# A change to a kernel

A Trainium2 kernel in raw Bass. Each change is traced through the code before it is run; then its result is given, and at the end why.

## The inputs

From the reference program:

~~~python
D_MODEL = 2048
BATCH = 1
SEQ = 512
DEPTH = 1
GRID_W = 64
CTX_LEN = 256
DIFF_HEADS = 8
DIFF_HALF = 64
DIFF_VDIM = 2 * DIFF_HALF
DIFF_W = DIFF_HEADS * DIFF_VDIM
MLSTM_HEADS = 8
MLSTM_DHEAD = 128
ML_W = MLSTM_HEADS * MLSTM_DHEAD
MLSTM_CONV = 5
MLSTM_CHUNK = 64
N_GATES = 4
MIX_W = DIFF_W + ML_W
IN_SPLITS = (DIFF_W, 2 * DIFF_W, 3 * DIFF_W, 3 * DIFF_W + 2 * ML_W,
             3 * DIFF_W + 3 * ML_W, 3 * DIFF_W + 4 * ML_W)
IN_COLS = 3 * DIFF_W + 4 * ML_W + N_GATES * MLSTM_HEADS
Q_BLOCK = 128
ROPE_BASE = 10000.0
PEER_HEADS = 8
PEER_NKEYS = 128
PEER_EXPERTS = PEER_NKEYS * PEER_NKEYS
PEER_DQ = 256
PEER_TOPK = 16
PEER_TOKEN_BLOCK = 128
DEEPNORM_ALPHA = (2.0 * DEPTH) ** 0.25
DEEPNORM_BETA = (8.0 * DEPTH) ** -0.25
LN_EPS = 1e-5
RMS_EPS = 1e-6
kernel_name = 'hybrid_diffattn_mlstm_peer_dit'
_drawn_inputs = setup_inputs
def setup_inputs(seed: int = 0) -> dict:
    key = jax.random.key(seed)
    ks = jax.random.split(key, 26)
    f32 = jnp.float32
    D, L, H = D_MODEL, DEPTH, MLSTM_HEADS
    def nrm(k, shape, s):
        return s * jax.random.normal(k, shape, f32)
    fgate_bias = jnp.linspace(3.0, 6.0, H, dtype=f32)
    gate_b = jnp.stack([nrm(ks[10], (L, H), 0.1),
                        fgate_bias + nrm(ks[11], (L, H), 0.1),
                        nrm(ks[12], (L, H), 0.1),
                        fgate_bias + nrm(ks[13], (L, H), 0.1)], axis=1)
    return {
        'x': nrm(ks[0], (BATCH, SEQ, D), 1.0),
        'c': nrm(ks[1], (BATCH, D), 1.0),
        'ctx': nrm(ks[2], (BATCH, CTX_LEN, D), 1.0),
        'c_ctx': nrm(ks[3], (D,), 1.0),
        'w_ada': nrm(ks[4], (L, D, 6 * D), 0.5 * D ** -0.5),
        'b_ada': nrm(ks[5], (L, 6 * D), 0.02),
        'w_in': nrm(ks[6], (L, D, IN_COLS), D ** -0.5),
        'conv_w': nrm(ks[7], (L, MLSTM_CONV, 2 * ML_W), MLSTM_CONV ** -0.5),
        'conv_b': nrm(ks[8], (L, 2 * ML_W), 0.02),
        'gate_b': gate_b,
        'diff_lambda': nrm(ks[9], (L, 4, DIFF_HALF), 0.1),
        'diff_norm_g': 1.0 + nrm(ks[14], (L, DIFF_VDIM), 0.02),
        'mlstm_norm_g': 1.0 + nrm(ks[15], (L, MLSTM_DHEAD), 0.02),
        'w_out': nrm(ks[16], (L, MIX_W, D), DEEPNORM_BETA * MIX_W ** -0.5),
        'ln1_g': 1.0 + nrm(ks[17], (L, D), 0.02),
        'ln1_b': nrm(ks[18], (L, D), 0.02),
        'ln2_g': 1.0 + nrm(ks[19], (L, D), 0.02),
        'ln2_b': nrm(ks[20], (L, D), 0.02),
        'peer_wq': nrm(ks[21], (L, D, PEER_HEADS * PEER_DQ), D ** -0.5),
        'peer_keys': nrm(ks[22], (L, 2, PEER_HEADS, PEER_NKEYS, PEER_DQ // 2), (PEER_DQ // 2) ** -0.5),
        'peer_u': nrm(ks[23], (L, PEER_EXPERTS, D), D ** -0.5),
        'peer_v': nrm(ks[24], (L, PEER_EXPERTS, D), DEEPNORM_BETA * (PEER_HEADS * PEER_TOPK) ** -0.5),
    }
def setup_inputs(seed=0):
    import zlib
    import numpy as np
    out = dict(_drawn_inputs(seed))
    spreads = {}
    factors = {'ctx': 3.04,
     'b_ada': 5.445,
     'conv_w': 3.541,
     'conv_b': 8.0,
     'diff_lambda': 8.0,
     'diff_norm_g': 8.0,
     'mlstm_norm_g': 8.0,
     'ln1_g': 2.82,
     'ln1_b': 2.84,
     'ln2_g': 2.919,
     'ln2_b': 2.871,
     'peer_wq': 7.441,
     'peer_keys': 7.458,
     'peer_u': 8.0,
     'peer_v': 7.443}
    for name, (base, spread) in spreads.items():
        noise = np.random.default_rng([zlib.crc32(name.encode()), seed]).standard_normal(out[name].shape)
        drawn = base * np.exp(spread * noise) if base else spread * noise
        out[name] = jnp.asarray(drawn.astype(out[name].dtype))
    for name, factor in factors.items():
        out[name] = (out[name] * factor).astype(out[name].dtype)
    return out
~~~

## The kernel

This version passes the check below. Parts that the changes do not touch are left out, as marked.

~~~python
import numpy as np
from contextlib import ExitStack
import concourse.bass as bass
from concourse import mybir
P = 128
D = 2048
KT = D // P
SEQ, CTX = 512, 256
T = SEQ + CTX
LT, CT = SEQ // P, CTX // P
H = 8
HD = 128
HALF = 64
NGATES = 4
CONV = 5
PAD = CONV // 2
GRID_W = 64
TOPK = 16
# ... lines 19 to 24 left out
CHUNK = 512
# ... lines 26 to 32 stand in the diff
WBUF = 4
QUARTERS = H * NPROJ * 4
NEG = -3.0e38
DT = 3
# ... lines 37 to 41 left out
GC = 16
# ... lines 43 to 49 stand in the diff
    with ExitStack() as top:
        def sb(name, shape, dt=f32, ctx=top):
            return ctx.enter_context(nc.sbuf_tensor(name, shape, dt))
        at = {}
        def sb_at(name, shape, dt=f32, ctx=top):
            at[name] = -(-nc.sbuf_base // 32) * 32
            return sb(name, shape, dt, ctx)
        def over(name, under, shape, dt=f32, skip=0):
            return nc.alloc_sbuf_tensor_at(name, shape, dt, offset=at[under] + skip)
# ... lines 59 to 73 stand in the diff
        colv = sb("colv", [P, 20, H], ctx=phase_a)
        m0b = sb("m0b", [P, 2, H], ctx=phase_a)
        Mrow = sb("Mrow", [H, 2, SEQ], ctx=phase_a)
        s_small = sem("small_loaded")
# ... lines 78 to 102 left out
        with b1:
# ... lines 104 to 114 left out
            with nc.Block() as block:
# ... lines 116 to 122 stand in the diff
                    sp.dma_start(lam4[:].rearrange("p a d -> p (a d)"), lamv.partition_broadcast(P)).then_inc(s_small, 16)
                    sp.dma_start(wg[:], wgate.rearrange("(k p) g -> p k g", p=P)).then_inc(s_small, 16)
                    wv = wada.rearrange("(k p) n -> p k n", p=P)
                    sp.dma_start(wr[:, 0, :, :], wv[:, :, 0:CHUNK]).then_inc(s_wa[0], 16)
                    sp.dma_start(wr[:, 1, :, :], wv[:, :, CHUNK:2 * CHUNK]).then_inc(s_wa[1], 16)
                    sp.dma_start(hT[:, :, 0:SEQ], xT.rearrange("(k p) t -> p k t", p=P)).then_inc(s_x, 16)
                    sp.dma_start(hT[:, :, SEQ:T], cxT.rearrange("(k p) t -> p k t", p=P)).then_inc(s_x, 16)
                    wv4 = wada.rearrange("(k p) (n c) -> p k n c", p=P, c=CHUNK)
                    with sp.Fori(1, SH_CHUNKS // 2) as n:
                        for j in range(2):
                            sp.wait_ge(s_ada_pe, 2 * n + j - 1)
                            sp.dma_start(wr[:, j, :, :], wv4[:, :, 2 * n + j, :]).then_inc(s_wa[j], 16)
# ... lines 135 to 138 left out
                def _(act):
# ... lines 140 to 209 left out
        w_loaded = [sem(f"proj_weights_loaded{i}") for i in range(WBUF)]
        s_tab = sem("tables_loaded")
        pe_qtr, act_evac, pool_w = sem("proj_quarters_summed"), sem("proj_kept"), sem("proj_weights_split")
        ml_stored, at_stored = sem("ml_out_stored"), sem("at_out_stored")
        dve_conv, act_silu = sem("conv_done"), sem("conv_silu_done")
# ... lines 215 to 222 left out
        act_exp, dve_w, pe_t = sem("scores_exp"), sem("weights"), sem("weights_turned")
# ... lines 224 to 238 stand in the diff
            rawc = sb("rawc", [P, CTX + 2 * PAD], ctx=phase_a)
# ... lines 240 to 243 left out
            vaug = sb("vaug", [P, LT + CT, HD + 2], ctx=phase_a)
            kw = sb("kw", [P, 2, CT, HD], ctx=phase_a)
            onesH = sb("onesH", [H, P], ctx=phase_a)
            C0 = sb("C0", [P, 2, HD + 1], ctx=phase_a)
# ... lines 248 to 254 stand in the diff
            gE = over("gE", "G", [H, 2, T], skip=24 * T)
            ones8 = over("ones8", "G", [H, T], skip=32 * T)
# ... lines 257 to 276 left out
            nm = sb("nm", [P, 2], ctx=phase_a)
# ... lines 278 to 283 stand in the diff
            TILE = {k: i for i, k in enumerate(MLK + DFK)}
# ... lines 285 to 290 stand in the diff
                    for g, dst in enumerate((gI[:, 0, :], gF[:, 0, :], gI[:, 1, :], gF[:, 1, :])):
                        sp.dma_start(dst, gts_dram[g * H:(g + 1) * H, :]).then_inc(s_gate_mv, 16)
                    sp.dma_start(rp[:].rearrange("p a t -> p (a t)"), rope).then_inc(s_tab, 16)
                    sp.dma_start(cw[:].rearrange("p a t -> p (a t)"), convw).then_inc(s_tab, 16)
                    sp.dma_start(cb[:], convb).then_inc(s_tab, 16)
                    for b in range(WBUF):
                        sp.dma_start(WR[:, b, :, :], wseq[b]).then_inc(w_loaded[b], 16)
                    def weights(r):
# ... lines 299 to 310 stand in the diff
                    def half(h, kind, j):
                        tile = TILE[kind]
# ... lines 313 to 317 left out
                        for q in (2 * j, 2 * j + 1):
                            pe.wait_ge(pool_w, 4 * NPROJ * h + 4 * tile + q + 1)
# ... lines 320 to 351 left out
                    def st(h, t):
# ... lines 353 to 357 left out
                    def nsum(h, t):
# ... lines 359 to 365 left out
                        bank = 5 if t % 2 == 0 else 3
# ... lines 367 to 373 stand in the diff
                        pe.wait_ge(dve_hn, h + 1)
# ... lines 375 to 396 left out
                    def turn(h, q):
                        pe.wait_ge(dve_w, 4 * h + q + 1)
                        if q == 0:
                            pe.wait_ge(act_v, h + 1)
                        else:
                            pe.wait_ge(dve_pn, 4 * h + q)
# ... lines 403 to 410 stand in the diff
                    def outT(h):
                        pe.wait_ge(dve_an, h + 1)
                        for t in range(LT):
                            last = pe.transpose(PS[:, 6, t * P:(t + 1) * P], on[:, t, :], ident)
                        last.then_inc(pe_o, 1)
# ... lines 416 to 420 left out
                    def stage_b(h, proj):
# ... lines 422 to 432 left out
                        if proj: half(g, "mv", 1)
                        pv(h, 1)
# ... lines 435 to 441 stand in the diff
                        half(0, kind, 1)
# ... lines 443 to 458 left out
                def _(act):
# ... lines 460 to 525 left out
                    def exps(h, q):
                        act.wait_ge(dve_max, 4 * h + q + 1)
                        for a in range(2):
                            act.activation(E[:, a, 0:SEQ], PS[:, 3 + a, :], ACT.Exp, scale=HALF ** -0.5, bias=nm[:, a:a + 1],
                                           accum_out=Z[:, 0, a:a + 1])
                            last = act.activation(E[:, a, SEQ:T], PS[:, 5, a * CTX:(a + 1) * CTX], ACT.Exp, scale=HALF ** -0.5,
                                                  bias=nm[:, a:a + 1], accum_out=Z[:, 1, a:a + 1])
# ... lines 533 to 539 left out
                    def stage_b(h, proj):
# ... lines 541 to 552 left out
                        exps(h, 3)
# ... lines 554 to 559 stand in the diff
                    act.drain()
                    act.activation(gE[:], gE[:], ACT.Ln, bias=1.0).then_inc(s_lf1, 1)
# ... lines 562 to 570 left out
                    act.wait_ge(ml_stored, 16 * H + 1)
                    act.wait_ge(at_stored, 16 * H + 1)
                @block.gpsimd
                def _(pool):
                    def mask(h, t):
                        pool.wait_ge(act_d, 4 * h + t + 1)
                        pool.sem_inc(s_passed)
                        for d, sign in ((0, 1), (1, -1)):
                            blk = DM[:, t % 2, d, t * P:(t + 1) * P]
                            last = pool.affine_select(out=blk, in_=blk, pattern=[[sign, P]], compare_op=ALU.is_ge, fill=0.0,
                                                      base=0, channel_multiplier=-sign)
# ... lines 582 to 609 left out
                def _(dve):
# ... lines 611 to 623 left out
                    def ctx_keys(h):
                        dve.tensor_scalar(Mh[:].rearrange("p d t -> p (d t)"), Mrow[:].rearrange("p d t -> p (d t)"),
                                          ident[0:H, bass.ds(h, 1)], None, ALU.mult)
                        dve.wait_ge(pe_m1, h + 1)
                        dve.tensor_copy(vaug[:, LT:LT + CT, 0:HD], PS[:, 7, 0:CTX].rearrange("p (t c) -> p t c", c=HD))
                        for d in range(2):
                            for t in range(CT):
                                last = dve.tensor_scalar(kw[:, d, t, :], PS[:, 7, (2 + t) * P:(3 + t) * P],
                                                         colv[:, 16 + d * CT + t, bass.ds(h, 1)], HD ** -0.5, ALU.mult, ALU.mult)
                        last.then_inc(dve_m1, 1)
                    def decayed_queries(h):
                        dve.wait_ge(act_g, h + 1)
                        for d in range(2):
                            last = dve.tensor_tensor(G[:, d, :], G[:, d, :], mq[:], ALU.mult)
                        last.then_inc(dve_qg, 1)
                    def decayed_scores(h, t):
                        dve.wait_ge(pool_d, 4 * h + t + 1)
# ... lines 641 to 647 stand in the diff
                        dve.scalar_tensor_tensor(sqd[:], src, 1.0, src, ALU.mult, ALU.mult, accum_out=o)
# ... lines 649 to 651 left out
                    def divide(h, t):
# ... lines 653 to 689 left out
                    def maxima(h, q):
                        dve.wait_ge(pe_s, 4 * h + q + 1)
                        dve.tensor_reduce(mx[:, 0:2], PS[:, 3:5, :], AX.X, ALU.max)
                        dve.tensor_reduce(mx[:, 2:4], PS[:, 5, :].rearrange("p (a c) -> p a c", a=2), AX.X, ALU.max)
                        dve.drain()
                        dve.tensor_tensor(nm[:], mx[:, 0:2], mx[:, 2:4], ALU.max)
                        dve.drain()
                        dve.tensor_scalar(nm[:], nm[:], -HALF ** -0.5, None, ALU.mult).then_inc(dve_max, 1)
                    def weights(h, q):
                        dve.wait_ge(act_exp, 4 * h + q + 1)
                        dve.tensor_tensor(rz[:], Z[:, 0, :], Z[:, 1, :], ALU.add)
                        dve.drain()
                        dve.reciprocal(rz[:], rz[:])
                        dve.drain()
                        dve.tensor_tensor(rz[:, 1:2], rz[:, 1:2], neglam[:], ALU.mult)
                        if q:
                            dve.wait_ge(pe_t, 4 * h + q)
                        dve.tensor_scalar(Wt[:], E[:, 0, :], rz[:, 0:1], None, ALU.mult)
                        dve.drain()
# ... lines 709 to 714 stand in the diff
                    def att_norm(h):
# ... lines 716 to 718 left out
                        dve.tensor_tensor(on[:], on[:], ss[:, 1, :].unsqueeze(2).to_broadcast([P, LT, HD]), ALU.mult).then_inc(dve_an, 1)
# ... lines 720 to 750 stand in the diff
                    dve.wait_ge(s_tab, 49)
# ... lines 752 to 790 left out
                    stage_a(H - 1)
                    stage_b(H - 1, False)
        sb_at("ring_place", [P, 2, KT, CHUNK])
        assert at["ring_place"] == at["hH"]
        mixT = sb_at("mixT", [P, KT, SEQ])
        x1 = sb_at("x1", [P, LT, D])
        x1_dram = nc.dram_tensor("x1_dram", (SEQ, D), f32, kind="Internal").ap()
        vecs = sb_at("vecs", [P, 4, D])
# ... lines 799 to 816 stand in the diff
        s_h2, s_hTpe, s_hTev = sem("peer_input"), sem("peer_input_turned"), sem("peer_input_turned_kept")
# ... lines 818 to 827 left out
        def row_stats(dve, tiles, sem_stat, sem_std, n):
            for t in tiles:
                dve.bn_aggr(mv2[:, t, :], st6[:, t, :, :].rearrange("p a b -> p (a b)"))
            ts = slice(tiles[0], tiles[-1] + 1)
            var = mv2[:, ts, 1:2].rearrange("p a b -> p (a b)")
            mean = mv2[:, ts, 0:1].rearrange("p a b -> p (a b)")
            dve.drain()
            dve.tensor_scalar(rsd[:, ts], var, LN_EPS, None, ALU.add).then_inc(sem_stat, 1)
            dve.wait_ge(sem_std, n)
            dve.reciprocal(rsd[:, ts], rsd[:, ts])
            dve.drain()
            return dve.scalar_tensor_tensor(nmr[:, ts], mean, -1.0, rsd[:, ts], ALU.mult, ALU.mult)
# ... lines 840 to 871 left out
        def dense_gelu(act, n):
            act.wait_ge(s_pa, GROUP * n + GROUP)
# ... lines 874 to 880 stand in the diff
            mixL = over("mixL", "mixT", [P, KT, SEQ], f32r)
# ... lines 882 to 888 stand in the diff
            pairT = over("pairT", "kys", [P, 3, DTOK], skip=4 * GROUP * DTOK)
            h2T = ring[:, 0, :, :]
# ... lines 891 to 917 left out
            keys2 = over("keys2", "kys", [P, 2, GC], skip=4 * GROUP * DTOK + 12 * DTOK)
            yg = carve(0, [P, LT, CHUNK], src=kys[:].rearrange("p a k -> p (a k)"))
# ... lines 920 to 948 stand in the diff
                        if t == 0:
                            sp.dma_start(kys[:].rearrange("p a k -> p (a k)"), keysT).then_inc(s_keys, 16)
                    for j in range(2):
                        sp.dma_start(wqb[:, j, :, :], wq[j]).then_inc(s_wq[j], 16)
                    with sp.Fori(1, PH) as n:
                        for j in range(2):
                            sp.wait_ge(s_qpe, 2 * n + j - 1)
                            sp.dma_start(wqb[:, j, :, :], wq[2 * n + j]).then_inc(s_wq[j], 16)
# ... lines 957 to 970 left out
                    for s in range(2):
# ... lines 972 to 990 stand in the diff
                                    tok, dst = slice(t * P, (t + 1) * P), PS[:, 4 * j + t, :]
                                    for i in range(OUK):
# ... lines 993 to 996 left out
                                last.then_inc(s_ope, 1)
# ... lines 998 to 1091 left out
                def _(act):
# ... lines 1093 to 1101 stand in the diff
                    with act.Fori(1, OUT_CHUNKS) as c:
                        for u in range(OUNITS):
                            out_high(c, u)
                    act.wait_ge(s_stat, 1)
                    act.activation(rsd[:], rsd[:], ACT.Sqrt).then_inc(s_std, 1)
                    def normalise(t):
                        act.activation(x1[:, t, :], x1[:, t, :], ACT.Identity, scale=rsd[:, t:t + 1], bias=nmr[:, t:t + 1]).then_inc(s_z, 1)
                    act.wait_ge(s_nmr, 1)
# ... lines 1110 to 1144 left out
                    with act.Fori(0, GROUNDS) as r:
                        for s in range(2):
                            act.wait_ge(s_gst[s], 16 * r + 1)
                            for c in range(2):
                                for b in range(2):
                                    act.wait_ge(s_gpe, 8 * r + 4 * s + 2 * c + b + 5)
                                    t0 = GC * c + 8 * b
                                    act.activation(GS[:, s, :, t0:t0 + 8], PS[:, 2 + 2 * b:4 + 2 * b, :].rearrange("p a (t i) -> p i (a t)", i=NKEYS),
                                                   ACT.Copy).then_inc(s_gev, 1)
                @block.vector
                def _(dve):
# ... lines 1156 to 1160 left out
                    for _ in range(2):
# ... lines 1162 to 1178 stand in the diff
                    dve.drain()
                    dve.tensor_tensor(vecs[:, 1, :], vecs[:, 1, :], tmp, ALU.add)
                    dve.tensor_tensor(vecs[:, 2, :], vecs[:, 2, :], lng[:, 0, :], ALU.mult)
                    dve.drain()
                    with dve.Fori(0, OUT_CHUNKS // 2) as n:
                        for j in range(2):
                            c = 2 * n + j
                            dve.wait_ge(s_ope, OUNITS * c + OUNITS)
# ... lines 1187 to 1189 left out
                            last.then_inc(s_cev, 1)
# ... lines 1191 to 1271 left out
        s_vh, s_vl = sem("v_high_parts"), sem("v_low_parts")
# ... lines 1273 to 1280 stand in the diff
            Vb = sb("Vb", [P, GROUP, D], ctx=b4)
            VL = over("VL", "ring_place", [P, GROUP, D], f32r, skip=8 * GROUP * D)
# ... lines 1283 to 1294 left out
            with nc.Block() as block:
                @block.sync
                def _(sp):
# ... lines 1298 to 1301 left out
                    def turn(n, more):
                        if more:
                            for j in range(GROUP):
                                sp.wait_ge(s_pa, GROUP * n + j + GROUP + 1)
                                u_block(sp, n + 2, j)
                        sp.wait_ge(s_m, n + 1)
                        g_block(n + 1)
                        for c in range(OUT_CHUNKS):
                            sp.wait_ge(s_po, NOUT * n + DT * (c + 1))
                            v_chunk(sp, n + 1, c)
# ... lines 1312 to 1344 left out
                    def turn(n, i, more):
                        v_rows(n, i, 0); v_rows(n, i, 1)
                        if more:
                            stage_in(n + 1, 1 - i)
                            u_rows(n + 1, 1 - i, 0); u_rows(n + 1, 1 - i, 1)
# ... lines 1350 to 1380 left out
                def _(act):
# ... lines 1382 to 1384 left out
                    def turn(n, more, last=False):
                        for c in range(OUT_CHUNKS):
                            v_high(n, c)
                        if more:
                            u_high(act, n + 2, 0)
                        act.wait_ge(s_act, n + 1)
                        act.activation(dots[:], dots[:], ACT.Gelu).then_inc(s_dgelu, 1)
                        if not last:
                            act.wait_ge(s_m, n + 1)
                            dense_gelu(act, n + 1)
                        if more:
                            u_high(act, n + 2, 1)
                    with act.Fori(0, NG - 2) as n:
# ... lines 1398 to 1407 stand in the diff
                        dve.wait_ge(s_vh, OUT_CHUNKS * n + c + 1)
# ... lines 1409 to 1418 left out
                    def add(n, o):
                        part = x1[:, o % DT, chunk[o // DT]]
# ... lines 1421 to 1456 left out
                    with dve.Fori(0, NG - 2) as n:
                        turn(n, True)
# ... lines 1459 to 1465 stand in the diff
                    for t in range(LT):
                        dve.tensor_tensor(x1[:, t, :], x1[:, t, :], vecs[:, 3, :], ALU.mult)
                        dve.drain()
                        dve.wait_ge(s_back[t], 16)
                        dve.scalar_tensor_tensor(h2[:, t, :], h2[:, t, :], ALPHA, x1[:, t, :], ALU.mult, ALU.add)
                        dve.drain()
# ... lines 1472 to 1478 stand in the diff
def constants():
    turn = np.zeros((P, P), np.float32)
# ... lines 1481 to 1486 left out
    iota = np.tile(np.arange(P, dtype=np.float32), (P, 1))
# ... lines 1488 to 1493 left out
    return np.concatenate([np.eye(P, dtype=np.float32), turn, iota], 1), rope
def kernel(x, c, ctx, c_ctx, w_ada, b_ada, w_in, conv_w, conv_b, gate_b, diff_lambda, diff_norm_g,
# ... lines 1496 to 1498 left out
    con = np.ascontiguousarray
    w_in = np.asarray(w_in)[0]
    b_ada = np.asarray(b_ada)[0]
    w = w_in[:, :NPROJ * H * HD].reshape(4, QK, P, NPROJ, H, HD)[:, :, :, [3, 4, 5, 6, 0, 1, 2]]
    consts, rope = constants()
# ... lines 1504 to 1510 stand in the diff
        "convb": con(np.asarray(conv_b)[0].reshape(2 * H, HD).T),
# ... lines 1512 to 1527 left out
~~~

## The check

Each version is built for the chip and then run in the instruction-level simulator with its race detector on. The run must end, and the outputs must be finite and agree with the reference within bounds. A version can fail by a data race, a semaphore race, a deadlock, NaN or inf, wrong values, a read of memory that it has not written, or a refusal by the build. The simulator fills memory that was never written with NaN and refuses most reads of bytes that still belong to an earlier tile.

## Change 1, to the kernel above

~~~diff
--- before.py
+++ after.py
@@ -26,7 +26,8 @@
 SH_CHUNKS = 2 * D // CHUNK
 OUK = 2
 OUNITS = KT // OUK
-REST_CHUNKS = 4 * D // CHUNK
+REST = 4 * D // CHUNK
+PIECES = 2 * KT
 OUT_CHUNKS = D // CHUNK
 NPROJ = 7
 QK = KT // 4
@@ -43,7 +44,7 @@
 GCHUNKS = DTOK // GT
 GROUNDS = GCHUNKS // 2
 assert (LT - DT) * NEXP == NG * GROUP
-def program(nc, xT, x, cxT, ccol, wada, bcol, brow, wseq, wgate, gbias, convw, convb, lamv, gcol,
+def program(nc, xT, x, cxT, ccol, wada, bcol, bcolr, wseq, wgate, gbias, convw, convb, lamv, gcol,
             wout, lnv, wq, keysT, peer_u, peer_v, peer_ut, consts, rope, out):
     f32, f32r, u32 = mybir.dt.float32, mybir.dt.float32r, mybir.dt.uint32
     ALU, ACT, AX = mybir.AluOpType, mybir.ActivationFunctionType, mybir.AxisListType
@@ -59,15 +60,15 @@
         def sem(name):
             return top.enter_context(nc.semaphore(name))
         PS = top.enter_context(nc.psum_tensor("PS", [P, 8, 512], f32))
-        cst = sb("cst", [P, 3 * P])
-        ident, rotm, iota = cst[:, 0:P], cst[:, P:2 * P], cst[:, 2 * P:3 * P]
-        iota16 = iota[:, 0:TOPK]
+        cst = sb("cst", [P, 2 * P])
+        ident, rotm = cst[:, 0:P], cst[:, P:2 * P]
         gates_dram = nc.dram_tensor("gates_dram", (GCHUNKS, P, NKEYS * GT), f32, kind="Internal").ap()
         s_passed = sem("gpsimd_waits_passed")
         silc = sb("silc", [P, 2, KT])
         neglam = sb("neglam", [P, 1])
         gains = sb("gains", [P, 2])
         mix_dram = nc.dram_tensor("mix_dram", (D, SEQ), f32, kind="Internal").ap()
+        vec_dram = nc.dram_tensor("vec_dram", (4, D), f32, kind="Internal").ap()
         phase_a = ExitStack()
         hH = sb_at("hH", [P, KT, T], f32r, ctx=phase_a)
         hL = sb("hL", [P, KT, T], f32r, ctx=phase_a)
@@ -116,7 +117,7 @@
                 @block.sync
                 def _(sp):
                     sp.dma_start(cc[:].rearrange("p a k -> p (a k)"), ccol).then_inc(s_small, 16)
-                    sp.dma_start(cst[:], consts).then_inc(s_small, 16)
+                    sp.dma_start(cst[:], consts[:, 0:2 * P]).then_inc(s_small, 16)
                     sp.dma_start(bc[:], bcol).then_inc(s_small, 16)
                     sp.dma_start(gb[:], gbias).then_inc(s_small, 16)
                     sp.dma_start(gains[:], gcol).then_inc(s_small, 16)
@@ -224,15 +225,25 @@
         act_wt, pe_p, dve_pn = sem("weights_kept"), sem("values_summed"), sem("attention_kept")
         dve_as, act_as, dve_an = sem("at_squares"), sem("at_rms"), sem("at_normed")
         pe_o, dve_dout = sem("at_out_turned"), sem("at_out_kept")
+        s_aw = [sem("ada_piece_loaded0"), sem("ada_piece_loaded1")]
+        s_aused = sem("ada_pieces_added")
+        s_acols, s_apT, s_arow = sem("ada_columns_ready"), sem("ada_columns_turned"), sem("ada_rows_kept_and_stored")
+        s_mix = [sem("mixer_output_loaded0"), sem("mixer_output_loaded1")]
+        s_o = [sem(f"out_unit_loaded{i}") for i in range(4)]
         ring = over("ring", "hH", [P, 2, KT, CHUNK])
-        s_wb = [sem("chunk_loaded0"), sem("chunk_loaded1")]
+        ov = wout.rearrange("(k p) (n c) -> p k n c", p=P, c=CHUNK)
+        oR = over("oR", "hH", [P, 4, OUK, CHUNK])
+        def out_unit(sp, c, u):
+            sp.dma_start(oR[:, u % 4, :, :], ov[:, u * OUK:(u + 1) * OUK, c, :]).then_inc(s_o[u % 4], 16)
+        def mix_rows(sp, i, k0, k1):
+            sp.dma_start(mixT[:, k0:k1, :], mix_dram.rearrange("(k p) t -> p k t", p=P)[:, k0:k1, :]).then_inc(s_mix[i], 16)
         with phase_a:
             WR = sb_at("WR", [P, WBUF, QK, P], ctx=phase_a)
             WL = over("WL", "WR", [P, WBUF, QK, P], f32r)
-            WH = sb("WH", [P, WBUF, QK, P], f32r, ctx=phase_a)
+            WH = sb_at("WH", [P, WBUF, QK, P], f32r, ctx=phase_a)
             mst = sb("mst", [P, 2, SEQ], ctx=phase_a)
             rp = sb("rp", [P, 2, SEQ], ctx=phase_a)
-            cw = sb("cw", [P, 2 * H, CONV], ctx=phase_a)
+            cw = sb_at("cw", [P, 2 * H, CONV], ctx=phase_a)
             cb = sb("cb", [P, 2 * H], ctx=phase_a)
             rawq = sb("rawq", [P, SEQ + 2 * PAD], ctx=phase_a)
             rawk = sb("rawk", [P, SEQ + 2 * PAD], ctx=phase_a)
@@ -248,7 +259,7 @@
             Mh = sb("Mh", [H, 2, SEQ], ctx=phase_a)
             G = sb_at("G", [P, 2, SEQ], ctx=phase_a)
             DM = sb("DM", [P, 2, 2, SEQ], ctx=phase_a)
-            SD = sb("SD", [P, 2, LT, SEQ], ctx=phase_a)
+            SD = sb("SD", [P, 2 * 10 * P], ctx=phase_a)
             gI = over("gI", "G", [H, 2, T])
             gF = over("gF", "G", [H, 2, T], skip=8 * T)
             gA = over("gA", "G", [H, 2, T], skip=16 * T)
@@ -278,6 +289,13 @@
             Z = sb("Z", [P, 2, 2], ctx=phase_a)
             rz = sb("rz", [P, 2], ctx=phase_a)
             on = sb("on", [P, LT, HD], ctx=phase_a)
+            AW = sb("AW", [P, 2, CHUNK], ctx=phase_a)
+            acc = sb("acc", [P, 2, CHUNK], ctx=phase_a)
+            colR = sb("colR", [P, 4 * REST], ctx=phase_a)
+            ones1 = sb("ones1", [P, 1], ctx=phase_a)
+            bcR = over("bcR", "cw", [P, 4 * REST])
+            rowR = over("rowR", "WH", [4 * REST, P])
+            mixT = over("mixT0", "hH", [P, KT, SEQ], skip=8 * KT * CHUNK)
             MLK, DFK = ("mq", "mk", "mv", "mo"), ("dq", "dk", "dv")
             HAS_CTX = {"mk", "mv", "dk", "dv"}
             BANK = {"mq": 0, "mk": 1, "mv": 0, "mo": 1, "dq": 0, "dk": 1, "dv": 0}
@@ -285,6 +303,9 @@
             CTXBANK = 2
             def spans(d, st):
                 return (st * P, SEQ) if d == 0 else (0, (st + 1) * P)
+            def sd(d, st, t0, t1):
+                base = 10 * P * d + P * (sum(LT - i for i in range(st)) - st if d == 0 else sum(i + 1 for i in range(st)))
+                return SD[:, base + t0:base + t1]
             with nc.Block() as block:
                 @block.sync
                 def _(sp):
@@ -299,12 +320,36 @@
                         for b in range(WBUF):
                             sp.wait_ge(pe_qtr, WBUF * r + b - WBUF + 1)
                             sp.dma_start(WR[:, b, :, :], wseq[WBUF * r + b]).then_inc(w_loaded[b], 16)
-                    with sp.Fori(1, QUARTERS // WBUF) as r:
+                    wv4 = wada.rearrange("(k p) (n c) -> p k n c", p=P, c=CHUNK)
+                    def ada_piece(h, i):
+                        sp.wait_ge(s_aused, PIECES * h + i + 1)
+                        sp.dma_start(AW[:, i % 2, :], wv4[:, i % KT, SH_CHUNKS + 2 * h + i // KT, :]).then_inc(s_aw[i % 2], 16)
+                    SPREAD = (0, 4, 7, 11, 17, 21, 26, 32)
+                    for r in range(1, 4):
                         weights(r)
-                    wv = wada.rearrange("(k p) (n c) -> p k n c", p=P, c=CHUNK)
+                    with sp.Fori(0, H - 1) as h:
+                        for r in range(NPROJ):
+                            weights(NPROJ * h + r + 4)
+                            for i in range(SPREAD[r], SPREAD[r + 1]):
+                                ada_piece(h, i)
+                    for r in range(3):
+                        weights(NPROJ * (H - 1) + r + 4)
+                        for i in range(SPREAD[r], SPREAD[r + 1]):
+                            ada_piece(H - 1, i)
+                    sp.wait_ge(dve_conv, 2 * H)
+                    sp.dma_start(bcR[:], bcolr).then_inc(s_tab, 16)
                     sp.wait_ge(pe_qtr, QUARTERS)
-                    for j in range(2):
-                        sp.dma_start(ring[:, j, :, :], wv[:, :, SH_CHUNKS + j, :]).then_inc(s_wb[j], 16)
+                    for i in range(SPREAD[3], PIECES):
+                        ada_piece(H - 1, i)
+                    sp.wait_ge(ml_stored, 16 * (H - 1) + 1)
+                    sp.wait_ge(at_stored, 16 * (H - 1) + 1)
+                    mix_rows(sp, 0, 0, H - 1)
+                    mix_rows(sp, 0, H, 2 * H - 1)
+                    for u in range(4):
+                        out_unit(sp, 0, u)
+                    sp.wait_ge(s_arow, 1)
+                    sp.dma_start(vec_dram.rearrange("a (q c) -> (a q) c", c=P), rowR[:]).then_inc(s_arow, 16)
+                    sp.wait_ge(s_arow, 1 + 16)
                 @block.tensor
                 def _(pe):
                     B = lambda i: PS[:, i, :]
@@ -367,7 +412,7 @@
                         for d in range(2):
                             o = PS[:, bank, 256 * d:256 * d + HD + 1]
                             for n, s in enumerate(range(0, t + 1) if d == 0 else range(t, LT)):
-                                pe.matmul(o, SD[:, d, s, t * P:(t + 1) * P], vaug[:, s, 0:HD + 1], start=(n == 0), stop=False)
+                                pe.matmul(o, sd(d, s, t * P, (t + 1) * P), vaug[:, s, 0:HD + 1], start=(n == 0), stop=False)
                             last = pe.matmul(o, G[:, d, t * P:(t + 1) * P], C0[:, d, :], start=False, stop=True)
                         last.then_inc(pe_n, 1)
                     def m5(h):
@@ -403,8 +448,14 @@
                         for t in range(LT + CT):
                             last = pe.transpose(PS[:, 6 + t // 4, (t % 4) * P:(t % 4 + 1) * P], Wt[:, t * P:(t + 1) * P], ident)
                         last.then_inc(pe_t, 1)
+                    def ada_columns(h, a):
+                        pe.wait_ge(s_aused, PIECES * h + KT * a + KT + 2)
+                        for q in range(CHUNK // P):
+                            pe.matmul(PS[:, 7, 384 + q:385 + q], acc[:, a, q * P:(q + 1) * P], ones1[:], start=True, stop=True)
                     def pv(h, q):
                         pe.wait_ge(act_wt, 4 * h + q + 1)
+                        if q in (0, LT - 1):
+                            ada_columns(h, q // (LT - 1))
                         for t in range(LT + CT):
                             last = pe.matmul(PS[:, 7, 256:384], WT[:, t, :], V[:, t, :], start=(t == 0), stop=(t == LT + CT - 1))
                         last.then_inc(pe_p, 1)
@@ -435,7 +486,11 @@
                         if proj: half(g, "mo", 0)
                         turn(h, 2); scores(h, 3)
                         if proj: half(g, "mo", 1)
-                        pv(h, 2); turn(h, 3); pv(h, 3); outT(h)
+                        pv(h, 2); turn(h, 3); pv(h, 3)
+                        if not proj:
+                            pe.wait_ge(s_acols, 1)
+                            pe.transpose(PS[0:4 * REST, 0, 0:P], colR[:], ident).then_inc(s_apT, 1)
+                        outT(h)
                     pe.wait_ge(s_tab, 48 + 1)
                     for kind in MLK:
                         half(0, kind, 0)
@@ -554,6 +609,9 @@
                         if proj: silu_k(g); keep_mo(g)
                         keep_wt(h, 3)
                         rms(1, dve_as, h + 1, act_as)
+                        if not proj:
+                            act.wait_ge(s_apT, 1)
+                            act.activation(rowR[:], PS[0:4 * REST, 0, 0:P], ACT.Copy).then_inc(s_arow, 1)
                         store(h, 1, at_stored)
                     act.wait_ge(s_abs, 1)
                     act.activation(gE[:], gE[:], ACT.Exp, scale=-1.0)
@@ -641,7 +699,7 @@
                         dve.wait_ge(pe_st, 4 * h + t + 1)
                         for d in range(2):
                             l0, l1 = spans(d, t)
-                            last = dve.scalar_tensor_tensor(SD[:, d, t, l0:l1], PS[:, 6 + t % 2, l0:l1], HD ** -0.5, DM[:, t % 2, d, l0:l1],
+                            last = dve.scalar_tensor_tensor(sd(d, t, l0, l1), PS[:, 6 + t % 2, l0:l1], HD ** -0.5, DM[:, t % 2, d, l0:l1],
                                                             ALU.mult, ALU.mult)
                         last.then_inc(dve_sd, 1)
                     def squares(o, src):
@@ -709,6 +767,8 @@
                         dve.scalar_tensor_tensor(Wt[:], E[:, 1, :], rz[:, 1:2], Wt[:], ALU.mult, ALU.add).then_inc(dve_w, 1)
                     def keep_att(h, q):
                         dve.wait_ge(pe_p, 4 * h + q + 1)
+                        if q in (0, LT - 1):
+                            dve.tensor_copy(colR[:, bass.ds(8 * h + 4 * (q // (LT - 1)), 4)], PS[:, 7, 384:388])
                         dve.tensor_copy(on[:, q, :], PS[:, 7, 256:384]).then_inc(dve_pn, 1)
                         dve.drain()
                         squares(ss[:, 1, q:q + 1], on[:, q, :])
@@ -720,31 +780,48 @@
                         dve.wait_ge(pe_o, h + 1)
                         dve.wait_ge(at_stored, 16 * h + 1)
                         dve.tensor_scalar(mst[:, 1, :], PS[:, 6, :], gains[:, 0:1], None, ALU.mult).then_inc(dve_dout, 1)
+                    def ada(h, a, k0, k1):
+                        for k in range(k0, k1):
+                            i = KT * a + k
+                            dve.drain()
+                            dve.wait_ge(s_aw[i % 2], 16 * (KT * h + i // 2) + 16)
+                            if k == 0:
+                                dve.tensor_scalar(acc[:, a, :], AW[:, i % 2, :], silc[:, 0, k:k + 1], None, ALU.mult).then_inc(s_aused, 1)
+                            else:
+                                dve.scalar_tensor_tensor(acc[:, a, :], AW[:, i % 2, :], silc[:, 0, k:k + 1], acc[:, a, :],
+                                                         ALU.mult, ALU.add).then_inc(s_aused, 1)
                     def stage_a(h):
-                        ctx_keys(h); decayed_queries(h)
+                        ctx_keys(h); ada(h, 0, 0, 2); decayed_queries(h); ada(h, 0, 2, 4)
                         for t in range(LT):
-                            decayed_scores(h, t)
+                            decayed_scores(h, t); ada(h, 0, t + 4, t + 5)
                         for t in range(LT):
-                            divide(h, t)
+                            divide(h, t); ada(h, 0, 2 * t + 8, 2 * t + 10)
                         ml_norm(h)
                     def stage_b(h, proj):
                         g = h + 1
-                        rope_qk(h); maxima(h, 0)
+                        rope_qk(h); maxima(h, 0); ada(h, 1, 0, 2)
                         if proj: conv_q(g)
-                        weights(h, 0); maxima(h, 1); weights(h, 1); keep_att(h, 0)
+                        weights(h, 0); maxima(h, 1); ada(h, 1, 2, 5); weights(h, 1); ada(h, 1, 5, 7); keep_att(h, 0)
                         if proj: conv_k(g)
-                        maxima(h, 2); weights(h, 2); keep_att(h, 1)
-                        maxima(h, 3); weights(h, 3); keep_att(h, 2); keep_att(h, 3)
+                        ada(h, 1, 7, 9); maxima(h, 2); ada(h, 1, 9, 12); weights(h, 2); ada(h, 1, 12, 13); keep_att(h, 1)
+                        maxima(h, 3); ada(h, 1, 13, KT); weights(h, 3); keep_att(h, 2); keep_att(h, 3)
+                        if not proj:
+                            dve.wait_ge(s_tab, 48 + 1 + 16)
+                            dve.drain()
+                            dve.tensor_tensor(colR[:], colR[:], bcR[:], ALU.add).then_inc(s_acols, 1)
                         att_norm(h)
                     for pad in (rawq[:, 0:PAD], rawq[:, PAD + SEQ:], rawk[:, 0:PAD], rawk[:, PAD + SEQ:], rawc[:, 0:PAD], rawc[:, PAD + CTX:]):
                         dve.memset(pad, 0.0)
                     dve.memset(vaug[:, :, HD:HD + 2], 1.0)
                     dve.memset(onesH[:], 1.0)
+                    dve.memset(ones1[:], 1.0)
                     dve.memset(qz[HALF:P, 0, :], 0.0)
                     dve.memset(qz[0:HALF, 1, :], 0.0)
                     dve.drain().then_inc(s_tab, 1)
                     for s in (ml_stored, at_stored):
                         dve.drain().then_inc(s, 1)
+                    for _ in range(2):
+                        dve.drain().then_inc(s_aused, 1)
                     dve.memset(ones8[:], 1.0)
                     dve.wait_ge(s_gate_mv, 64)
                     dve.scalar_tensor_tensor(gE[:], gF[:], -1.0, gF[:], ALU.mult, ALU.max).then_inc(s_abs, 1)
@@ -799,18 +876,18 @@
         lng = sb_at("lng", [P, 2, D])
         eidx = sb("eidx", [P, NG, GROUP], u32)
         gate = sb("gate", [P, NG, GROUP])
+        iota = sb("iota", [P, P])[:, :]
+        iota16 = iota[:, 0:TOPK]
         st6 = sb("st6", [P, LT, 4, 6])
         mv2 = sb("mv2", [P, LT, 2])
         rsd = sb("rsd", [P, LT])
         nmr = sb("nmr", [P, LT])
         h2 = mixT[:].rearrange("p k t -> p (k t)").rearrange("p (t d) -> p t d", t=LT)
-        s_mix, s_mh = sem("mixer_output_loaded"), sem("mixer_output_high")
-        s_o = [sem(f"out_unit_loaded{i}") for i in range(4)]
+        s_mh = sem("mixer_output_high")
         s_oh, s_ol, s_ope = sem("out_unit_high"), sem("out_unit_low"), sem("out_units_multiplied")
         s_nmr, s_z, s_zused, s_x1 = sem("ln_stats_final"), sem("rows_normalised"), sem("normalised_rows_used"), sem("residual_ready")
         s_ld3, s_x3 = sem("vectors_loaded"), sem("residual_and_ln1_loaded")
-        s_rep = sem("silu_spread3")
-        s_cpe, s_cev = sem("chunk_summed"), sem("chunk_kept")
+        s_cev = sem("chunk_kept")
         s_keys = sem("keys_loaded")
         s_wq = [sem("query_weights_loaded0"), sem("query_weights_loaded1")]
         s_stat, s_std = sem("ln_stats"), sem("ln_std")
@@ -874,7 +951,6 @@
             act.activation(gl[:], PS[:, 0:GROUP, 0:DTOK], ACT.Gelu).then_inc(s_ge, 1)
         b3 = ExitStack()
         with b3:
-            oR = over("oR", "ring_place", [P, 4, OUK, CHUNK])
             oL = over("oL", "ring_place", [P, 4, OUK, CHUNK], f32r)
             oH = over("oH", "ring_place", [P, 4, OUK, CHUNK], f32r, skip=4 * OUK * CHUNK * 4)
             mixH = over("mixH", "ring_place", [P, KT, SEQ], f32r, skip=KT * CHUNK * 4)
@@ -882,7 +958,6 @@
             wqb = sb_at("wqb", [P, 2, KT, P], ctx=b3)
             kys = sb_at("kys", [P, 2 * PH, NKEYS], ctx=b3)
             gl = over("gl", "kys", [P, GROUP, DTOK])
-            silB = wqb[:, 0, :, :]
             O2 = over("O2", "lng", [P, 2, GC, P])
             W1 = over("W1", "wqb", [P, 2, GC, P])
             GS = over("GS", "x1", [P, 2, NKEYS, GT])
@@ -920,29 +995,24 @@
             with nc.Block() as block:
                 @block.sync
                 def _(sp):
-                    wv = wada.rearrange("(k p) (n c) -> p k n c", p=P, c=CHUNK)
-                    ov = wout.rearrange("(k p) (n c) -> p k n c", p=P, c=CHUNK)
-                    for i in range(4):
-                        sp.dma_start(vecs[:, i, :], brow[i:i + 1, :].partition_broadcast(P)).then_inc(s_ld3, 16)
-                    sp.dma_start(mixT[:], mix_dram.rearrange("(k p) t -> p k t", p=P)).then_inc(s_mix, 16)
-                    with sp.Fori(1, REST_CHUNKS // 2) as n:
-                        for j in range(2):
-                            sp.wait_ge(s_cpe, 2 * n + j - 1)
-                            sp.dma_start(ring[:, j, :, :], wv[:, :, SH_CHUNKS + 2 * n + j, :]).then_inc(s_wb[j], 16)
+                    mix_rows(sp, 1, H - 1, H)
+                    mix_rows(sp, 1, 2 * H - 1, 2 * H)
+                    def vector(i):
+                        sp.dma_start(vecs[:, i, :], vec_dram[i:i + 1, :].partition_broadcast(P)).then_inc(s_ld3, 16)
+                    vector(0)
                     sp.dma_start(x1[:], x.rearrange("(t p) d -> p t d", p=P)).then_inc(s_x3, 16)
+                    for u in range(4, OUNITS):
+                        sp.wait_ge(s_ope, u - 3)
+                        out_unit(sp, 0, u)
+                    for i in range(1, 4):
+                        vector(i)
                     for i in range(2):
                         sp.dma_start(lng[:, i, :], lnv[i:i + 1, :].partition_broadcast(P)).then_inc(s_x3, 16)
-                    def out_unit(c, u):
-                        sp.dma_start(oR[:, u % 4, :, :], ov[:, u * OUK:(u + 1) * OUK, c, :]).then_inc(s_o[u % 4], 16)
-                    sp.wait_ge(s_cpe, REST_CHUNKS - 1)
-                    for u in range(OUNITS):
-                        if u >= 4:
-                            sp.wait_ge(s_ope, u - 3)
-                        out_unit(0, u)
+                    sp.dma_start(iota, consts[:, 2 * P:3 * P]).then_inc(s_x3, 16)
                     with sp.Fori(1, OUT_CHUNKS) as c:
                         for u in range(OUNITS):
                             sp.wait_ge(s_ope, OUNITS * c + u - 3)
-                            out_unit(c, u)
+                            out_unit(sp, c, u)
                     for t in range(LT):
                         sp.wait_ge(s_x1, t + 1)
                         sp.dma_start(x1_dram[t * P:(t + 1) * P, :], x1[:, t, :]).then_inc(s_spill, 16)
@@ -972,19 +1042,10 @@
                         sp.wait_ge(s_gst[s], 16 * GROUNDS + 1)
                 @block.tensor
                 def _(pe):
-                    pe.wait_ge(s_rep, 1)
-                    with pe.Fori(0, REST_CHUNKS // 2) as n:
-                        for j in range(2):
-                            pe.wait_ge(s_wb[j], 16 * n + 16)
-                            pe.wait_ge(s_cev, 2 * n + j + 1)
-                            for k in range(KT):
-                                last = pe.matmul(PS[:, j, :], silB[:, k, :], ring[:, j, k, :], start=(k == 0), stop=(k == KT - 1))
-                            last.then_inc(s_cpe, 1)
-                    pe.wait_ge(s_cev, REST_CHUNKS + 2)
                     with pe.Fori(0, OUT_CHUNKS // 2) as n:
                         for j in range(2):
                             c = 2 * n + j
-                            pe.wait_ge(s_cev, c + REST_CHUNKS + 1)
+                            pe.wait_ge(s_cev, c + 1)
                             for u in range(OUNITS):
                                 pe.wait_ge(s_ol, OUNITS * c + u + 1)
                                 for t in range(LT):
@@ -1093,9 +1154,11 @@
                     def out_high(c, u):
                         act.wait_ge(s_o[u % 4], 16 * (2 * c + u // 4) + 16)
                         act.activation(oH[:, u % 4, :, :], oR[:, u % 4, :, :], ACT.Copy).then_inc(s_oh, 1)
-                    act.wait_ge(s_mix, 16)
-                    act.wait_ge(s_cpe, REST_CHUNKS)
                     for u in range(OUNITS):
+                        if u == 0:
+                            act.wait_ge(s_mix[0], 32)
+                        elif u == H // OUK - 1:
+                            act.wait_ge(s_mix[1], 32)
                         ks = slice(u * OUK, (u + 1) * OUK)
                         act.activation(mixH[:, ks, :], mixT[:, ks, :], ACT.Copy).then_inc(s_mh, 1)
                         out_high(0, u)
@@ -1162,17 +1225,9 @@
                         dve.drain().then_inc(s_gev, 1)
                     for _ in range(4):
                         dve.drain().then_inc(s_gpe, 1)
-                    dve.tensor_copy(silB, silc[:, 0, :].unsqueeze(2).to_broadcast([P, KT, P])).then_inc(s_rep, 1)
-                    dve.wait_ge(s_ld3, 4 * 16)
-                    vflat = vecs[:].rearrange("p a d -> p (a d)")
-                    with dve.Fori(0, REST_CHUNKS // 2) as n:
-                        for j in range(2):
-                            dve.wait_ge(s_cpe, 2 * n + j + 1)
-                            part = vflat[:, bass.ds((2 * n + j) * CHUNK, CHUNK)]
-                            dve.tensor_tensor(part, PS[:, j, :], part, ALU.add).then_inc(s_cev, 1)
-                    dve.drain()
+                    dve.wait_ge(s_ld3, 64)
+                    dve.wait_ge(s_x3, 16 * 4)
                     dve.tensor_scalar(vecs[:, 2, :], vecs[:, 2, :], 1.0, None, ALU.add)
-                    dve.wait_ge(s_x3, 16 * 3)
                     tmp = kys[:].rearrange("p a k -> p (a k)")
                     dve.drain()
                     dve.tensor_tensor(tmp, lng[:, 1, :], vecs[:, 2, :], ALU.mult)
@@ -1273,8 +1328,7 @@
         s_po, s_m, s_add = sem("dense_outputs"), sem("dense_gated"), sem("dense_added")
         s_gdone = sem("sums_done")
         s_ln4, s_back = sem("ln2_loaded"), [sem(f"residual_back{t}") for t in range(LT)]
-        s_nmr4, s_z4, s_gained = sem("ln2_stats_final"), sem("ln2_rows_normalised"), sem("ln2_rows_gained")
-        s_stat4, s_std4 = sem("ln2_stats"), sem("ln2_std")
+        s_gained = sem("ln2_rows_gained")
         s_y, s_out = sem("rows_finished"), sem("rows_stored")
         with b4:
             Ub = lng
@@ -1398,10 +1452,10 @@
                         turn(n, True)
                     turn(NG - 2, False); turn(NG - 1, False, True)
                     for t in range(LT):
-                        act.wait_ge(s_stat4, t + 1)
-                        act.activation(rsd[:, t:t + 1], rsd[:, t:t + 1], ACT.Sqrt).then_inc(s_std4, 1)
-                        act.wait_ge(s_nmr4, t + 1)
-                        act.activation(h2[:, t, :], h2[:, t, :], ACT.Identity, scale=rsd[:, t:t + 1], bias=nmr[:, t:t + 1]).then_inc(s_z4, 1)
+                        act.wait_ge(s_stat, t + 2)
+                        act.activation(rsd[:, t:t + 1], rsd[:, t:t + 1], ACT.Sqrt).then_inc(s_std, 1)
+                        act.wait_ge(s_nmr, t + 2)
+                        act.activation(h2[:, t, :], h2[:, t, :], ACT.Identity, scale=rsd[:, t:t + 1], bias=nmr[:, t:t + 1]).then_inc(s_z, 1)
                 @block.vector
                 def _(dve):
                     def v_low(n, c):
@@ -1459,7 +1513,7 @@
                     turn(NG - 2, False); turn(NG - 1, False)
                     dve.drain().then_inc(s_gdone, 1)
                     def gained(t):
-                        dve.wait_ge(s_z4, t + 1)
+                        dve.wait_ge(s_z, LT + t + 1)
                         if t == 0:
                             dve.wait_ge(s_ln4, 32)
                         dve.tensor_tensor(h2[:, t, :], h2[:, t, :], lng[:, 0, :], ALU.mult).then_inc(s_gained, 1)
@@ -1472,7 +1526,7 @@
                         for i in range(4):
                             dve.bn_stats(st6[:, t, i, :], h2[:, t, i * 512:(i + 1) * 512])
                         dve.drain()
-                        row_stats(dve, [t], s_stat4, s_std4, t + 1).then_inc(s_nmr4, 1)
+                        row_stats(dve, [t], s_stat, s_std, t + 2).then_inc(s_nmr, 1)
                         if t:
                             gained(t - 1)
                     gained(LT - 1)
@@ -1504,7 +1558,7 @@
     arrays = {
         "xT": con(np.asarray(x)[0].T), "x": con(np.asarray(x)[0]), "cxT": con(np.asarray(ctx)[0].T),
         "ccol": con(np.concatenate([np.asarray(c)[0].reshape(KT, P).T, np.asarray(c_ctx).reshape(KT, P).T], 1)),
-        "wada": con(np.asarray(w_ada)[0]), "bcol": con(b_ada[:2 * D].reshape(2 * KT, P).T), "brow": con(b_ada[2 * D:].reshape(4, D)),
+        "wada": con(np.asarray(w_ada)[0]), "bcol": con(b_ada[:2 * D].reshape(2 * KT, P).T), "bcolr": con(b_ada[2 * D:].reshape(4 * KT, P).T),
         "wseq": con(w.transpose(4, 3, 0, 2, 1, 5).reshape(QUARTERS, P, QK, P)),
         "wgate": con(w_in[:, 7 * H * HD:]), "gbias": con(np.asarray(gate_b)[0].reshape(NGATES * H, 1)),
         "convw": con(np.asarray(conv_w)[0].reshape(CONV, 2 * H, HD).transpose(2, 1, 0).reshape(P, 2 * H * CONV)),
~~~

### Trace

1. The diff, in order.
 - Constants: `REST` = 16, `PIECES` = 32; `brow` becomes `bcolr`.
 - `cst` shrinks to 2 blocks, and `vec_dram` (4, D) is new.
 - New semaphores `s_aw`, `s_aused`, `s_acols`, `s_apT`, `s_arow`; `s_mix` and `s_o` move earlier.
 - `oR` lies over `hH`, `mixT0` over `hH` + 65536, `rowR` over `WH`, `bcR` over `cw`.
 - `SD` is packed from [P,2,4,512] to 2560 columns through `sd`. `AW`, `acc`, `colR`, `ones1` are new.
 - SP: interleaved ada pieces, early mix rows, out units 0..3, and the vector store.
 - PE: `ada_columns` in bank 7, columns 384:388; transpose of `colR` into bank 0.
 - ACT: `rowR` copy. DVE: `ada`, `colR`, seeds.
 - b3: the chunk matmuls, `silB`, `s_cpe`, `s_rep` go; `iota` is loaded there.
 - b4: `s_stat`, `s_std`, `s_nmr`, `s_z` are reused.

2. `sd` packing. d=0: st=0 maps to 0..4P; st=1 has base 4P-P=3P, so 4P..7P; st=2 has base 5P, so 7P..9P; st=3 has base 6P, so 9P..10P. d=1: bases 10P, 11P, 13P, 16P with spans 1, 2, 3, 4 blocks, ending at 20P = 2560. PE reads s<=t for d=0 and s>=t for d=1, always inside a written span. The mapping is disjoint and complete.

3. Do the gate overlays still fit over `G`? `G` 4096 + `DM` 8192 + `SD` 10240 = 22528 bytes; before it was 28672. `gE` takes 18432..24576 and `ones8` 24576..27648, on partitions 0..7. Both now reach past `SD` into up to 5120 bytes of the next tensors, whose declarations are left out. Harm needs a tensor there that is live during the gate prologue, such as `qz`, whose zeros are set before `dve.memset(ones8[:], 1.0)`. The printed lines do not place `qz`. `vaug`, `onesH`, `C0`, `rawq` come before `G` and are safe. This stays open, as a risk rather than a finding.

4. Ring of ada pieces. Two seeds. Piece 0 waits for 1, piece 1 for 2, piece 2 for 3, which is piece 0 used. Piece 31 of head 0 waits for 32, piece 29 used. Head 7, piece 31: 32*7+32 = 256 = 2 + 254, again piece 29 used. DVE waits `16 * (KT * h + i // 2) + 16`: 16 per slot use and 16 uses per slot per head. Each slot has its own semaphore with one DMA in flight, as the Trainium skill's page on DMA asks. The `dve.drain()` before every step covers the accumulation in `acc`.

5. Can SP's interleaving hang? `weights(7h+4)` is dq of head h, then pieces 0..3; piece 3 needs piece 1, used right after `ctx_keys`. `weights(7h+5)` is followed by pieces 4..6; piece 6 needs piece 4, used after `decayed_scores(h, 0)`. Tile dv is issued after that, and PE's order of dv against `st` is left out. `weights(7h+7)` (mq) precedes piece 11, and `conv_q(g)` needs only mq. Piece 20 needs piece 18, k=2, after `maxima(h, 1)`. Piece 25 needs k=7, after `conv_k(g)`, whose mk weights came at 7h+8. Piece 31 needs k=13, after `maxima(h, 3)`. The last block issued is 49+2+4 = 55, and 56 blocks exist. No cycle appears in the printed lines.

6. `ada_columns`. It waits 32h+16a+18, so all 16 pieces of half a plus 2 seeds. DVE's stage_a covers 0..2, 2..4, 4..8, 8..16; stage_b covers 0, 2, 5, 7, 9, 12, 13, 16. Both end before the instruction that PE's q=0 or q=3 result gates. It stands after the `act_wt` wait in `pv`, and the preceding `turn(h, 3)` waits `dve_pn` 4h+3, so bank 7 has no reader. The Trainium skill's PSUM page says a start clears the bits of the whole bank; `pv`'s own group opens after these one-shot matmuls, so nothing open is cut. `keep_att` copies `colR` after `pe_p`. `acc` is rewritten one head later, after that wait.

7. Columns to rows. `colR` column 8h+4a+q is 4*(2h+a)+q, matching `bcolr` reshaped (64, P).T. `pe.transpose` yields 64x128 in bank 0, after all projections are kept. `bcR` is 256 bytes within `cw`'s 320, loaded after `dve_conv` 2H; the increments per head are left out, but two convolutions per head agree. `s_tab` reaches 65. `rowR` is 512 bytes in `WH`, written after PE's last use. ACT waits `s_apT` after `rms`; DVE raises `s_acols` before `att_norm`, and PE transposes before `outT`, so no loop forms. SP waits 17 on `s_arow` before leaving.

8. Early loads. `hH` and `hL` are 49152 bytes each. `mixT0` covers 65536..98304, exactly to the end of `hL`; `oR` is 16384 bytes in `hH`. Both follow `pe_qtr` QUARTERS. Mix rows 0..6 and 8..14 follow 16*7+1 on both stores. Rows 7 and 15 load in b3, after ACT's 16H+1 waits. ACT waits `s_mix[0]` at u=0 and `s_mix[1]` at u=3, which is rows 6..7. The bytes written as `mixT0` are read as `mixT` at the same address, which the assert on `ring_place` and its 65536 bytes fix.

9. b3 order. SP waits `s_ope` 1..4 before vectors 1..3, `lng`, `iota`, while DVE first waits `s_ld3` 64 and `s_x3` 64. Would DVE be needed for `s_ope`? Its printed path up to the chunk loop issues no low part, and the loop opens with `s_ope` 8, so low parts must come from another engine. PE's `s_cev` c+1 needs the two seeds: the old loop waited 2n+j+1 and then REST_CHUNKS+2, so two exist. SP therefore gets past unit 7. `s_x3` counts x1, two lng, iota = 64.

10. b4 counters. b3 leaves `s_stat` = 1, `s_std` = 1, `s_nmr` = 1, `s_z` = 4. The waits t+2 and LT+t+1 fit each increment.

11. Space: phase A gains 8192 + 256 + 32 and loses 6144 + 512, about 1.8 KiB; the total cannot be formed.

12. Weighing. Counts, bank use and overlays close on the printed lines. The riskiest closed access is the early load into `hL`'s bytes, closed by `sp.wait_ge(pe_qtr, QUARTERS)`. The gate overlay spilling past `SD` remains unproven either way. The forecast leans to a pass.

Verdict before the run: it passes the check (chance of passing: 57 in 100).

### Result

The version read memory that it had not written, or went out of bounds.

~~~text
RuntimeError: Attempt to read data for sbuf tensor mixT (id: 86) accessed memory that's potentially conflicting with
  - mixT0_357 (line 59, 
~~~

## Trying a fix

The message says that a read through the tensor `mixT` met bytes that still belong to `mixT0`, created on line 59, the `return` of `over`; the message is cut after that. In phase A, `mix_rows` runs while the name `mixT` is the overlay "mixT0", so rows 0..6 and 8..14 are written through it. Later `mixT = sb_at("mixT", [P, KT, SEQ])` rebinds the name to a second tensor at the same address, and ACT's first copy into `mixH` reads through that one. Step 8 closed this by address, but the check goes by tensor. The added overlay line set it off. Loads and readers need one tensor. The low parts likely read `mixT` in left-out lines, so keeping the name on the overlay and only reserving the place covers them too. `oR`, `bcR` and `rowR` each keep one tensor.

~~~diff
--- before.py
+++ after.py
@@ -870,5 +870,6 @@
         sb_at("ring_place", [P, 2, KT, CHUNK])
         assert at["ring_place"] == at["hH"]
-        mixT = sb_at("mixT", [P, KT, SEQ])
+        sb_at("mixT", [P, KT, SEQ])
+        assert at["mixT"] == at["hH"] + 8 * KT * CHUNK
         x1 = sb_at("x1", [P, LT, D])
         x1_dram = nc.dram_tensor("x1_dram", (SEQ, D), f32, kind="Internal").ap()
~~~

Early rows, rows 7 and 15, ACT's reads and the view `h2` now all use the overlay, while `at["mixT"]` still places `mixL`. The space total is unchanged, and 2 * 16 * 512 * 4 = 65536 bytes makes the new assert hold. `ring` already carried data across the end of phase A in this way. The run had reached the mixer's output, so what remains is a fault hidden behind it: the vectors, the late `iota` load or the reused counters, whose printed counts close. Chance of passing: 81 in 100.

The patched version passed the check.

The pass confirms that one handle for loads and reads quiets the refusal; the patched version was not run on a chip. Bytes, transfers and waits stay as before, so the patch satisfies the check rather than curing a data fault. It gives up no overlap and no part of the change. That the low parts read `mixT` was a guess at left-out lines, and the pass does not prove it. The two lines were tested only together.

## Why change 1 failed

The deciding rule comes from the check: most reads of bytes that still belong to an earlier tile are refused, and the run shows that an equal address under another handle does not lift this. Before the change, one DMA into `mixT[:]` filled the buffer under the handle that ACT read. By the code's addresses, a chip would read the intended data; that was not run.

The trace in hindsight. Step 8 stood at the fault and closed it: "The bytes written as `mixT0` are read as `mixT` at the same address". It assumed that equal addresses are enough, where the owner of the bytes had to be compared as well.

The diff itself shows the contrast: `oR` moved up and its old declaration in b3 was deleted, but that of `mixT` was not.

Step 12 then ranked the early load by ordering alone, and its claim that the overlays close did not hold for `mixT0`. The overhang in step 3 recounts to 5120 bytes past `SD`. The patched version keeps that packing and passed, so it was no fault under this check.

To carry over. When a load moves ahead of its buffer's declaration through an overlay, list for each later read the tensor handle that wrote those bytes. Under this checker most reads fail when the bytes were last written through a different tensor, even at an equal address, and a Python rebinding can hide the switch. Placing a second tensor over the same bytes is allowed when the data read through it was also written through it, as with `oR` over `hH`.
